# A change to a kernel

A Trainium2 kernel in Tile for eight cores. Each change is traced through the code before it is run; then its result is given, and at the end why.

## The inputs

From the reference program:

~~~python
D_MODEL = 1024
BATCH = 1
SEQ = 2048
DEPTH = 1
HEAD_DIM = 64
D_MIX = D_MODEL
D_ATTN = D_MIX // 2
D_SGU = D_MIX - D_ATTN
N_ATTN_HEADS = D_ATTN // HEAD_DIM
N_SGU_GROUPS = D_SGU // HEAD_DIM
SGU_GROUP_DIM = D_SGU // N_SGU_GROUPS
D_IN_PROJ = 3 * D_ATTN + 2 * D_SGU
DILATED_BRANCHES = ((128, 1), (512, 4), (2048, 16))
SGU_CHUNK = 128
D_FF = 4 * D_MODEL
N_REL_BUCKETS = 32
REL_MAX_DISTANCE = 1024
RMS_EPS = 1e-6
LN_EPS = 1e-5
NEG_INF = -1e30
kernel_name = "hymba_dilated_attn_gmlp_sandwich"
_drawn_inputs = setup_float32
def setup_float32(seed: int = 0) -> dict:
    key = jax.random.key(0)
    ks = jax.random.split(key, 16)
    f32 = jnp.float32
    def nrm(k, shape, scale):
        return jax.random.normal(k, shape, f32) * scale
    def gain(k, shape):
        return 1.0 + 0.05 * jax.random.normal(k, shape, f32)
    return {
        "x": jax.random.normal(ks[0], (BATCH, SEQ, D_MODEL), f32),
        "g_pre_mix": gain(ks[1], (DEPTH, D_MODEL)),
        "w_in": nrm(ks[2], (DEPTH, D_MODEL, D_IN_PROJ), D_MODEL ** -0.5),
        "sgu_ln_g": gain(ks[3], (DEPTH, D_SGU)),
        "sgu_ln_b": nrm(ks[4], (DEPTH, D_SGU), 0.02),
        "sgu_w": nrm(ks[5], (DEPTH, N_SGU_GROUPS, SGU_CHUNK, SGU_CHUNK), SGU_CHUNK ** -0.5),
        "sgu_b": gain(ks[6], (DEPTH, N_SGU_GROUPS, SGU_CHUNK)),
        "w_out": nrm(ks[7], (DEPTH, D_MIX, D_MODEL), D_MIX ** -0.5),
        "g_post_mix": gain(ks[8], (DEPTH, D_MODEL)),
        "g_pre_ffn": gain(ks[9], (DEPTH, D_MODEL)),
        "w_ff1": nrm(ks[10], (DEPTH, D_MODEL, D_FF), D_MODEL ** -0.5),
        "w_ff2": nrm(ks[11], (DEPTH, D_FF, D_MODEL), D_FF ** -0.5),
        "g_post_ffn": gain(ks[12], (DEPTH, D_MODEL)),
        "rel_bias": nrm(ks[13], (N_REL_BUCKETS, N_ATTN_HEADS), 0.5),
    }
def setup_float32(seed=0):
    import zlib
    import numpy as np
    out = dict(_drawn_inputs(seed))
    spreads = {}
    factors = {'sgu_ln_b': 5.746}
    for name, (base, spread) in spreads.items():
        noise = np.random.default_rng([zlib.crc32(name.encode()), seed]).standard_normal(out[name].shape)
        drawn = base * np.exp(spread * noise) if base else spread * noise
        out[name] = __import__('jax').numpy.asarray(drawn.astype(out[name].dtype))
    for name, factor in factors.items():
        out[name] = (out[name] * factor).astype(out[name].dtype)
    return out
def setup_inputs():
    return {k: jnp.asarray(v).astype(jnp.bfloat16) for k, v in setup_float32(0).items()}
~~~

## The kernel

This version passes the check below.

~~~python
import math
import ml_dtypes
import numpy as np
import concourse.bass as bass
from concourse import mybir
from concourse.libnrt import PhysicalAddress, get_fabric
from concourse.replica_groups import logical_to_physical_core_id
BF = mybir.dt.bfloat16
F32 = mybir.dt.float32
I32 = mybir.dt.int32
AF = mybir.ActivationFunctionType
OP = mybir.AluOpType
AX = mybir.AxisListType
ET = mybir.EngineType
SYNC = mybir.DependencyInfo(mybir.DependencyClass.Sync, mybir.DependencyReason.DATA)
NOSYNC = mybir.DependencyInfo(mybir.DependencyClass.NoSync, mybir.DependencyReason.DATA)
G = [list(range(8))]
NEG = -1e30
DILS = (1, 4, 16)
VB = 384
def input_shard_spec():
    seq = ("core_a", "core_b", "hbm")
    return {"x": (None, seq, None), "rel_bias": (None, seq)}
def _bucket(rel):
    n = np.abs(rel)
    nf = np.maximum(n, 1).astype(np.float32)
    large = 8 + (np.log(nf / np.float32(8)) / np.float32(math.log(128.0)) * np.float32(8)).astype(np.int32)
    large = np.minimum(large, 15)
    return np.where(rel > 0, 16, 0) + np.where(n < 8, n, large)
def _onehot():
    oh = np.zeros((32, 2, 3, 129), np.float32)
    for b, d in enumerate(DILS):
        for s in range(2):
            oh[_bucket(np.arange(-64, 65) * (d if s else -d)), s, b, np.arange(129)] = 1.0
    return oh.reshape(32, 774).astype(ml_dtypes.bfloat16)
def kernel(tc, ins, outs):
    nc = tc.nc
    with tc.manual_schedule(engines={ET.PE, ET.SP, ET.DVE, ET.Activation, ET.Pool}):
        _body(tc, nc, ins, outs)
def _body(tc, nc, ins, outs):
    x = ins["x"][0]
    w_in = ins["w_in"][0].rearrange("(k p) c -> p k c", p=128)
    w_out = ins["w_out"][0].rearrange("(k p) c -> p k c", p=128)
    w1 = ins["w_ff1"][0].rearrange("(k p) c -> p k c", p=128)
    w2 = ins["w_ff2"][0].rearrange("(k p) c -> p k c", p=128)
    out = outs[0][0].rearrange("(r i p) c -> p i r c", p=128, i=2)
    onehot_d = nc.inline_tensor(_onehot(), name="onehot_c")
    fvec = nc.dram_tensor("fvec", [3, VB], BF)
    mscr = nc.dram_tensor("mscr", [3, 2048], F32)
    with tc.sbuf_pool(name="pers", bufs=1) as P, tc.sbuf_pool(name="wts", bufs=14) as W, \
            tc.psum_pool(name="ps", bufs=4) as PS:
        att = tc.sbuf_pool(name="att", bufs=1)
        A = att.__enter__()
        xt = P.tile([128, 2, 1024], BF, name="xt")
        graw = [P.tile([8, 128], BF, name=f"graw{z}") for z in range(2)]
        xv = x.rearrange("(i p) c -> p i c", p=128)
        nc.sync.dma_start(out=xt[:, 0, :], in_=xv[:, 0, :])
        nc.scalar.dma_start(out=graw[0][:], in_=ins["g_pre_mix"][0].rearrange("(k p) -> k p", p=128))
        ident = P.tile([128, 128], BF, name="ident")
        nc.gpsimd.memset(ident[:], 0.0)
        nc.gpsimd.affine_select(out=ident[:], in_=ident[:], compare_op=OP.not_equal, fill=1.0, base=0,
                                pattern=[[-1, 128]], channel_multiplier=1)
        nc.sync.dma_start(out=xt[:, 1, :], in_=xv[:, 1, :])
        def wtile(src, name, shape=(128, 8, 512), after=None):
            t = W.tile(list(shape), BF, name=name, tag="w")
            d = nc.sync.dma_start(out=t[:], in_=src)
            if after is not None:
                tc.add_manual_dep(d.ins, after.ins.name, SYNC, reason="pace")
            return t
        wq = W.tile([128, 8, 512], BF, name="wq", tag="w")
        for z in range(4):
            nc.sync.dma_start(out=wq[:, 2 * z:2 * z + 2, :], in_=w_in[:, 2 * z:2 * z + 2, 0:512])
        wk = W.tile([128, 8, 512], BF, name="wk", tag="w")
        for z in range(2):
            for y in range(2):
                nc.sync.dma_start(out=wk[:, 4 * y:4 * y + 4, 256 * z:256 * z + 256],
                                  in_=w_in[:, 4 * y:4 * y + 4, 512 + 256 * z:768 + 256 * z])
            if z == 0:
                nc.sync.dma_start(out=graw[1][:], in_=ins["g_pre_ffn"][0].rearrange("(k p) -> k p", p=128))
                onehot = A.tile([32, 774], BF, name="onehot", tag="vg", bufs=2)
                nc.sync.dma_start(out=onehot[:], in_=onehot_d[:, :])
                rb = P.tile([32, 1], BF, name="rb")
                nc.sync.dma_start(out=rb[:], in_=ins["rel_bias"][:, :])
                rbrow = P.tile([1, 32], BF, name="rbrow")
                nc.sync.dma_start(out=rbrow[:], in_=ins["rel_bias"][:, :].rearrange("n o -> o n"))
        wv = W.tile([128, 8, 512], BF, name="wv", tag="w")
        for z in range(2):
            nc.sync.dma_start(out=wv[:, :, 256 * z:256 * z + 256], in_=w_in[:, :, 1024 + 256 * z:1280 + 256 * z])
        mhalf = P.tile([128, 1], F32, name="mhalf")
        nc.vector.memset(mhalf[:], -0.5)
        eps = P.tile([128, 1], F32, name="eps")
        nc.vector.memset(eps[:], 1e-6)
        warm = P.tile([128, 1], F32, name="warm")
        nc.scalar.activation(warm[:], mhalf[:], AF.Gelu_apprx_tanh)
        fvs = []
        for z in range(2):
            fv = A.tile([1, 3, VB], BF, name="fv", tag="fv", bufs=2)
            nc.gpsimd.memset(fv[:], NEG)
            fvs.append(fv)
        wz = A.tile([128, 512], BF, name="wz", tag="pT", bufs=6)
        nc.vector.memset(wz[:], 0.0)
        wp = PS.tile([128, 512], F32, name="warm_ps", tag="o")
        for _ in range(5):
            nc.tensor.matmul(wp[:], wz[:, 0:128], wz[:], start=True, stop=True)
        ones = P.tile([128, 128], F32, name="ones")
        nc.gpsimd.memset(ones[:], 1.0)
        flip = P.tile([128, 128], BF, name="flip")
        nc.gpsimd.memset(flip[:], 0.0)
        nc.gpsimd.affine_select(out=flip[:], in_=flip[:], compare_op=OP.not_equal, fill=1.0, base=-127,
                                pattern=[[1, 128]], channel_multiplier=1)
        half = P.tile([128, 2], BF, name="half")
        nc.gpsimd.memset(half[:], 0.0)
        nc.gpsimd.memset(half[0:64, 0:1], 1.0)
        nc.gpsimd.memset(half[64:128, 1:2], 1.0)
        def bank(tag, name, dt=F32):
            return PS.tile([128, 512 if dt == F32 else 1024], dt, name=name, tag=tag)
        def st(name, n=1):
            return P.tile([128, n], F32, name=name, tag="small", bufs=32)
        def rstd_of(ssq, d, eps, name, scale=None):
            m = st(name + "m")
            nc.vector.tensor_scalar(m[:], ssq, 1.0 / d if scale is None else scale, eps, OP.mult, OP.add)
            r = st(name + "r")
            nc.gpsimd.tensor_tensor(r[:], m[:], mhalf[:], OP.pow)
            return r
        gT = P.tile([128, 16], F32, name="gT")
        def sumsq(src, nm, dve=False):
            sq = P.tile([128, 1024], BF, name=nm + "sq", tag="junk", bufs=2)
            ss = P.tile([128, 1], F32, name=nm + "ss")
            if dve:
                nc.vector.scalar_tensor_tensor(sq[:], src, 1.0, src, OP.mult, OP.mult, accum_out=ss[:])
            else:
                nc.scalar.activation(sq[:], src, AF.Square, accum_out=ss[:])
            return ss
        def transposed(hn, dstT, goff, nm, i, first=1, tag="b", halves=(0, 1)):
            for hf in halves:
                pt = bank(tag, nm + f"pt{hf}", BF)
                for z in range(4):
                    k = 4 * hf + z
                    nc.tensor.transpose(pt[:, z * 128:(z + 1) * 128], hn[:, k * 128:(k + 1) * 128], ident[:])
                for z in range(4):
                    k = 4 * hf + z
                    o = dstT[:, k, i * 128:(i + 1) * 128]
                    if hf == first:
                        nc.scalar.activation(o, pt[:, z * 128:(z + 1) * 128], AF.Copy, scale=gT[:, goff + k:goff + k + 1])
                    else:
                        nc.vector.tensor_scalar(o, pt[:, z * 128:(z + 1) * 128], gT[:, goff + k:goff + k + 1], None, OP.mult)
        sguT = P.tile([128, 4, 256], BF, name="sguT")
        attnT = P.tile([128, 4, 256], BF, name="attnT")
        band = P.tile([128, 3, 256], BF, name="band")
        b1 = P.tile([128, 16, 16], BF, name="b1")
        b4 = P.tile([128, 4, 64], BF, name="b4")
        b16 = P.tile([128, 128], BF, name="b16")
        if True:
            hT = A.tile([128, 8, 256], BF, name="hT")
            qk = A.tile([128, 2, 2048], BF, name="qk")
            nc.gpsimd.memset(qk[64:128, :, :], 0.0)
            def gains(z):
                t = bank("b", f"gT_ps{z}", BF)
                nc.tensor.transpose(t[:, 0:8], graw[z][:], ident[0:8, 0:8])
                nc.vector.tensor_copy(gT[:, 8 * z:8 * z + 8], t[:, 0:8])
            gains(0)
            ks = [(0, 2, 4, 6, 7), (1, 3, 5)]
            banks = ((0, 2), (1, 3, 5), (4, 6, 7))
            pts = []
            def slot(i, k):
                for e, b in enumerate(banks):
                    if k in b:
                        return pts[i][e][:, b.index(k) * 128:b.index(k) * 128 + 128]
            for i in range(2):
                pts.append([bank("oob"[e], f"n{i}pt{e}", BF) for e in range(3)])
                for k in sum(banks, ()):
                    nc.tensor.transpose(slot(i, k), xt[:, i, k * 128:(k + 1) * 128], ident[:])
                for e in range(2):
                    for k in ks[e]:
                        o, src = hT[:, k, i * 128:(i + 1) * 128], slot(i, k)
                        if e:
                            nc.scalar.activation(o, src, AF.Copy, scale=gT[:, k:k + 1])
                        else:
                            nc.vector.tensor_scalar(o, src, gT[:, k:k + 1], None, OP.mult)
            xx = [sumsq(xt[:, 0, :], "n0"), sumsq(xt[:, 1, :], "n1", dve=True)]
            rs = []
            for i in range(2):
                m = st(f"n{i}m")
                nc.vector.tensor_scalar(m[:], xx[i][:], 1.0 / 1024, 1e-6, OP.mult, OP.add)
                r = P.tile([128, 1], F32, name=f"n{i}r")
                nc.gpsimd.tensor_tensor(r[:], m[:], mhalf[:], OP.pow)
                rs.append(r)
            diag = A.tile([128, 256], F32, name="diag", tag="rc", bufs=2)
            rrow = A.tile([128, 256], F32, name="rrow")
            for i in range(2):
                nc.vector.tensor_scalar(diag[:, 128 * i:128 * i + 128], ident[:], rs[i][:], None, OP.mult)
            def row_factors():
                t = bank("o", "rrow_ps")
                nc.tensor.matmul(t[:, 0:256], ones[:], diag[:], start=True, stop=True)
                nc.scalar.activation(rrow[:], t[:, 0:256], AF.Copy)
            sqk = A.tile([64, 8, 2, 256], BF, name="sqk", tag="s8")
            sv = A.tile([64, 8, 256], BF, name="sv", tag="s4")
            vT = A.tile([64, 2048], BF, name="vT", tag="r4")
            vaug = A.tile([128, 3, 16, 128], BF, name="vaug")
            nc.gpsimd.memset(vaug[:, :, :, 64:128], 1.0)
            def proj_q():
                ts = [bank("b", f"pjq{h}") for h in range(2)]
                for k in range(8):
                    for m in range(4):
                        nc.tensor.matmul(ts[m // 2][:, m % 2 * 256:m % 2 * 256 + 256], wq[:, k, m * 128:(m + 1) * 128], hT[:, k, :],
                                         start=(k == 0 and m % 2 == 0), stop=(k == 7), skip_group_check=True)
                bias_vectors()
                row_factors()
                gains(1)
                for h in range(2):
                    evict(0, (2 * h, 2 * h + 1), ts[h])
            def proj(w, which):
                for ms in ((0, 1), (2, 3)) if which != 1 else ((0, 1), (2,), (3,)):
                    t = bank("b", f"pj{which}{ms[0]}")
                    for k0 in (0, 4):
                        for u, m in enumerate(ms):
                            for k in range(k0, k0 + 4):
                                nc.tensor.matmul(t[:, u * 256:(u + 1) * 256], w[:, k, m * 128:(m + 1) * 128], hT[:, k, :],
                                                 start=(k == 0 and u == 0), stop=(k == 7), skip_group_check=True)
                    evict(which, ms, t)
            def evict(which, ms, t):
                n = len(ms)
                for par in range(2):
                    hs = slice(2 * ms[0] + par, 2 * ms[-1] + par + 1, 2)
                    o = sqk[:, hs, which, :] if which < 2 else sv[:, hs, :]
                    ps_ = slice(64 * par, 64 * par + 64)
                    nc.vector.scalar_tensor_tensor(o, t[ps_, 0:256 * n].rearrange("p (u n) -> p u n", u=n), 0.125 if which == 0 else 1.0,
                                                   rrow[ps_, :].unsqueeze(1).broadcast_to([64, n, 256]), OP.mult, OP.mult)
            def bias_vectors():
                for z in range(2):
                    t = bank("o", f"fv_ps{z}")
                    nc.tensor.matmul(t[0:1, 0:387], rb[:], onehot[:, 387 * z:387 * z + 387], start=True, stop=True)
                    nc.vector.tensor_copy(fvs[z][:, :, 127:256], t[0:1, 0:387].rearrange("p (b n) -> p b n", b=3))
                for b in range(3):
                    a = fvs[0][0:1, b, 0:256]
                    rows = [list(z) for z in a.ap]
                    nc.gpsimd.dma_start(out=band[:, b, :], in_=bass.AP(a.tensor, a.offset, [rows[0], [1, 128], [1, 256]]))
                nc.gpsimd.dma_start(out=fvec[:, :].unsqueeze(0), in_=fvs[1][:])
            proj_q()
            proj(wk, 1)
            qkr = qk[0:64].rearrange("p i (r f) -> p i r f", r=8)
            with tc.collective(replica_groups=G, shared_outs=[qkr, vT[:]], sems=2) as cc:
                inc = cc.remote_dma_broadcast_einops(qkr, sqk[:], remote_sem=cc.sems[0],
                                                     rearrange="R p S i f -> S p i R f")
                wzv = W.tile([128, 8, 512], BF, name="wzv", tag="w")
                for z in range(2):
                    nc.sync.dma_start(out=wzv[:, 4 * z:4 * z + 4, :], in_=w_in[:, 4 * z:4 * z + 4, 2048:2560])
                wzu = W.tile([128, 8, 512], BF, name="wzu", tag="w")
                nc.sync.dma_start(out=wzu[:, :, 0:256], in_=w_in[:, :, 1536:1792])
                proj(wv, 2)
                cc.wait_inc(cc.sems[0], inc, acquire=[qkr])
                inc2 = cc.remote_dma_broadcast_einops(vT[:].rearrange("p (r f) -> p r f", r=8), sv[:],
                                                      remote_sem=cc.sems[1], rearrange="R p S f -> S p R f")
                trig = cc.last_trigger
                cc.wait_inc(cc.sems[1], inc2, acquire=[vT[:]])
            wsraw = A.tile([128, 8, 128], BF, name="wsraw")
            d = nc.sync.dma_start(out=wsraw[:], in_=ins["sgu_w"][0].rearrange("g t s -> t g s"))
            tc.add_manual_dep(d.ins, trig.ins.name, SYNC, reason="pace")
            lng = A.tile([128, 512], BF, name="lng")
            nc.sync.dma_start(out=lng[:], in_=ins["sgu_ln_g"][0].partition_broadcast(128))
            lnb = A.tile([128, 512], BF, name="lnb")
            nc.sync.dma_start(out=lnb[:], in_=ins["sgu_ln_b"][0].partition_broadcast(128))
            bst = A.tile([128, 4, 128], BF, name="bst")
            sb4 = ins["sgu_b"][0].rearrange("(p h) t -> h p t", h=2)
            for h in range(2):
                nc.sync.dma_start(out=bst[64 * h:64 * h + 64, :, :], in_=sb4[h].partition_broadcast(64))
            gpm = P.tile([128, 1024], BF, name="gpm")
            gpf = P.tile([128, 1024], BF, name="gpf")
            nc.sync.dma_start(out=wzu[:, :, 256:512], in_=w_in[:, :, 1792:2048])
            wo = [None, None]
            wo[1] = wtile(w_out[:, 4:8, :], "wo1", (128, 4, 1024))
            wo[0] = wtile(w_out[:, 0:4, :], "wo0", (128, 4, 1024))
            nc.sync.dma_start(out=gpm[:], in_=ins["g_post_mix"][0].partition_broadcast(128))
            w1t = [wtile(w1[:, :, 512 * j:512 * j + 512], f"w1_{j}") for j in range(2)]
            q, kk = qk[:, 0, :], qk[:, 1, :]
            sq = A.tile([128, 2048], BF, name="sqn", tag="s8")
            nc.scalar.activation(sq[0:64, 0:1024], q[0:64, 0:1024], AF.Square)
            nc.vector.tensor_tensor(sq[64:128, :], kk[0:64, :], kk[0:64, :], OP.mult)
            nc.vector.tensor_tensor(sq[0:64, 1024:2048], q[0:64, 1024:2048], q[0:64, 1024:2048], OP.mult)
            vn = []
            def ln_stats(i):
                bs = st(f"bs{i}", 6)
                nc.vector.bn_stats(bs[:], vgs[i][:])
                mv = st(f"mv{i}", 2)
                nc.vector.bn_aggr(mv[:], bs[:])
                lns.append((mv, rstd_of(mv[:, 1:2], 1, 1e-5, f"ln{i}")))
            def ln_apply(i):
                mv, r = lns[i]
                v = A.tile([128, 512], BF, name=f"vn{i}")
                nc.gpsimd.tensor_scalar(v[:], vgs[i][:], mv[:, 0:1], r[:], OP.subtract, OP.mult)
                nc.gpsimd.tensor_tensor(v[:], v[:], lng[:], OP.mult)
                nc.gpsimd.tensor_tensor(v[:], v[:], lnb[:], OP.add)
                vn.append(v)
            lns = []
            q16 = q.rearrange("p (a r) -> p r a", r=16)
            k16 = kk.rearrange("p (a r) -> p r a", r=16)
            k4 = kk.rearrange("p (l r) -> p r l", r=4)
            qr = q.rearrange("p (a c r) -> p r c a", c=4, r=4)
            v16 = vT[:].rearrange("p (a r) -> p r a", r=16)
            v4 = vT[:].rearrange("p (l r) -> p r l", r=4)
            v1 = vT[:].rearrange("p (j i) -> p j i", j=16)
            def vtrans(b, act=False):
                t = bank("o" if act else "b", f"vt{b}", BF)
                for j in range(16):
                    src = v1[:, j, :] if b == 0 else v16[:, j, :] if b == 2 else v4[:, j // 4, 128 * (j % 4):128 * (j % 4) + 128]
                    nc.tensor.transpose(t[:, 64 * j:64 * j + 64], src, ident[0:64, 0:64])
                o, src = vaug[:, b, :, 0:64], t[:].rearrange("p (j d) -> p j d", d=64)
                if act:
                    nc.scalar.activation(o, src, AF.Copy)
                else:
                    nc.vector.tensor_copy(o, src)
            uT = A.tile([128, 4, 256], BF, name="uT")
            vgs = []
            def zv(i):
                t = bank("b", f"zv{i}")
                for k in range(8):
                    nc.tensor.matmul(t[:], hT[:, k, i * 128:(i + 1) * 128], wzv[:, k, :], start=(k == 0), stop=(k == 7))
                vg = A.tile([128, 512], F32, name="vg", tag="vg", bufs=2)
                nc.scalar.activation(vg[:], t[:], AF.Gelu_apprx_tanh, scale=rs[i][:])
                vgs.append(vg)
            zv(0)
            t = bank("o", "bn14")
            nc.tensor.matmul(t[:], flip[:], band[:, 0:2, :], start=True, stop=True)
            t2 = bank("o", "bn16")
            nc.tensor.matmul(t2[:, 0:128], flip[:], band[:, 2, 64:192], start=True, stop=True)
            nc.scalar.activation(b1[:].rearrange("p (r c) a -> p r c a", r=4),
                                 t[:, 0:256].rearrange("p (a c r) -> p r c a", c=4, r=4), AF.Copy)
            nc.scalar.activation(b4[:], t[:, 256:512].rearrange("p (a c) -> p c a", c=4), AF.Copy)
            nc.vector.tensor_copy(b16[:], t2[:, 0:128])
            mx = P.tile([128, 2], BF, name="mxn")
            def norms():
                t = bank("b", "nrm")
                for j in range(16):
                    nc.tensor.matmul(t[:, 2 * j:2 * j + 2], sq[:, 128 * j:128 * j + 128], half[:], start=True, stop=True)
                nc.vector.tensor_reduce(mx[:], t[:, 0:32].rearrange("p (j w) -> p w j", w=2), AX.X, OP.max)
            def zu(pr, between=None):
                t = bank("b", f"zu{pr}")
                for u in range(2):
                    m = 2 * pr + u
                    for k in range(8):
                        nc.tensor.matmul(t[:, u * 256:(u + 1) * 256], wzu[:, k, m * 128:(m + 1) * 128], hT[:, k, :],
                                         start=(k == 0), stop=(k == 7))
                if between:
                    between()
                z = A.tile([128, 2, 256], F32, name="zur", tag="rc", bufs=2)
                nc.vector.tensor_tensor(z[:], t[:].rearrange("p (u n) -> p u n", u=2),
                                        rrow[:].unsqueeze(1).broadcast_to([128, 2, 256]), OP.mult)
                nc.scalar.activation(uT[:, 2 * pr:2 * pr + 2, :], z[:], AF.Gelu_apprx_tanh)
            zu(0, norms)
            ln_stats(0)
            vtrans(0)
            flag = P.tile([1, 1], I32, name="flag")
            m2 = P.tile([1, 4], F32, name="m2")
            nc.vector.tensor_reduce(m2[:, 2:3], rbrow[:], AX.X, OP.max, apply_absolute_value=True)
            t = bank("b", "nrmT", BF)
            for w in range(2):
                nc.tensor.transpose(t[0:1, 128 * w:128 * w + 128], mx[:, w:w + 1], ident[:])
            nc.vector.tensor_reduce(m2[:, 0:2], t[0:1, 0:256].rearrange("p (w n) -> p w n", w=2), AX.X, OP.max)
            nc.vector.tensor_scalar(m2[:, 3:4], m2[:, 0:1], m2[:, 1:2], 900.0, OP.mult, OP.is_gt)
            nc.vector.scalar_tensor_tensor(flag[:], m2[:, 2:3], 8.0, m2[:, 3:4], OP.is_gt, OP.max)
            zv(1)
            nc.scalar.preload_act_table_set("natural_log_exp_and_others")
            ln_apply(0)
            vtrans(1)
            vtrans(2, act=True)
            fl = nc.values_load(flag[0:1, 0:1], engines=[ET.PE, ET.DVE, ET.Pool])
            with tc.If(fl > 0):
                bn = A.tile([128, 3, 256], BF, name="bn", tag="rc", bufs=2)
                nc.gpsimd.dma_start(out=bn[:], in_=bass.AP(fvec, 0, [[1, 128], [VB, 3], [1, 256]]))
                mst = A.tile([128, 3, 16], F32, name="mst", tag="rc", bufs=2)
                q1 = q.rearrange("p (j i) -> p j i", j=16)
                q4 = q.rearrange("p (l r) -> p r l", r=4)
                def maxes(qs, ks, bias, width, o, nm):
                    t = bank("b", nm)
                    n = len(qs)
                    tv = t[:].rearrange("p (u w) -> p u w", u=n)[:, :, 0:width]
                    for u in range(n):
                        nc.tensor.matmul(tv[:, u, :], qs[u], ks[u], start=(u == 0), stop=False, skip_group_check=True)
                    for u, bt in enumerate(bias):
                        nc.tensor.matmul(tv if len(bias) == 1 else tv[:, u, :], flip[:], bt, start=False, stop=True,
                                         skip_group_check=True)
                    nc.vector.tensor_reduce(o, tv, AX.X, OP.max)
                def pairs(qv, kv, nt, b, j0):
                    L = 128 * nt
                    for j in range(1, nt - 1, 2):
                        maxes([qv(j), qv(j + 1)], [kv[:, 128 * z - 64:128 * z + 192] for z in (j, j + 1)],
                              [bn[:, b, :].unsqueeze(1).broadcast_to([128, 2, 256])], 256, mst[:, b, j0 + j:j0 + j + 2],
                              f"mp{b}_{j0}_{j}")
                    maxes([qv(0), qv(nt - 1)], [kv[:, 0:192], kv[:, L - 192:L]], [bn[:, b, 64:256], bn[:, b, 0:192]], 192,
                          mst[:, b, j0:j0 + nt:nt - 1], f"me{b}_{j0}")
                pairs(lambda j: q1[:, j, :], kk, 16, 0, 0)
                for r4 in range(4):
                    pairs(lambda j: q4[:, r4, 128 * j:128 * j + 128], k4[:, r4, :], 4, 1, 4 * r4)
                    rs = range(4 * r4, 4 * r4 + 4)
                    maxes([q16[:, r, :] for r in rs], [k16[:, r, :] for r in rs],
                          [bn[:, 2, 64:192].unsqueeze(1).broadcast_to([128, 4, 128])], 128, mst[:, 2, 4 * r4:4 * r4 + 4], f"m16_{r4}")
                wr = [mscr[0].rearrange("(j i) -> i j", j=16), mscr[1].rearrange("(j i r) -> i r j", r=4, j=4),
                      mscr[2].rearrange("(i j) -> i j", j=16)]
                for b in range(3):
                    src = mst[:, b, :] if b != 1 else mst[:, 1, :].rearrange("p (r j) -> p r j", r=4)
                    nc.gpsimd.dma_start(out=wr[b], in_=src)
                m3 = A.tile([128, 3, 128], F32, name="m3", tag="rc", bufs=2)
                for b in range(3):
                    nc.gpsimd.dma_start(out=m3[64:80, b, :], in_=mscr[b].rearrange("(a r) -> r a", r=16))
                mj = A.tile([128, 128], BF, name="mj", tag="rc", bufs=2)
                rr = slice(64, 80)
                nc.vector.tensor_tensor(m3[rr, 0], m3[rr, 0], m3[rr, 1], OP.max)
                nc.vector.tensor_tensor(mj[rr], m3[rr, 0], m3[rr, 2], OP.max)
                nc.vector.tensor_tensor(q[rr].rearrange("p (a r) -> p a r", r=16),
                                        mj[rr].unsqueeze(2).broadcast_to([16, 128, 16]),
                                        ident[rr, 64:80].unsqueeze(1).broadcast_to([16, 128, 16]), OP.mult)
                nc.vector.memset(kk[rr], -1.0)
            so = A.tile([64, 8, 256], BF, name="so", tag="s4")
            so_t = so[:].rearrange("p s (a c r) -> p r c s a", c=4, r=4)
            o_ps = [bank("o", f"o{r}") for r in range(4)]
            ov = [o[:].rearrange("p (c a) -> p c a", c=4) for o in o_ps]
            def scores(parts, n, name, dve=False):
                t = bank("b", name)
                for z, (ks, qs, c0, shp, bt) in enumerate(parts):
                    o = t[:, c0:c0 + int(np.prod(shp))]
                    if len(shp) == 2:
                        o = o.rearrange("p (c a) -> p c a", c=shp[0])
                    elif len(shp) == 3:
                        o = o.rearrange("p (r c a) -> p r c a", r=shp[0], c=shp[1])
                    nc.tensor.matmul(o, ks, qs, start=(z == 0), stop=dve, skip_group_check=True)
                for z, (ks, qs, c0, shp, bt) in enumerate(parts):
                    if bt is None:
                        continue
                    m = int(np.prod(bt.shape[1:]))
                    if not dve:
                        nc.tensor.matmul(t[:, c0:c0 + m], ident[:], bt, start=False, stop=True, skip_group_check=True)
                    else:
                        tv = t[:, c0:c0 + m].rearrange("p (u a) -> p u a", u=bt.shape[1])
                        nc.vector.tensor_tensor(tv, tv, bt, OP.add)
                p = A.tile([128, 512], BF, name="p_" + name, tag="pT", bufs=6)
                nc.scalar.activation(p[:, 0:n], t[:, 0:n], AF.Exp)
                return p
            def task1(jp):
                parts, pv, c0 = [], [], 0
                for j in (2 * jp, 2 * jp + 1):
                    lo, hi = max(0, 8 * j - 4), min(128, 8 * j + 12)
                    wl, m = lo - (8 * j - 4), hi - lo
                    parts.append((kk[:, 128 * j:128 * j + 128], qr[:, :, :, lo:hi], c0, (4, 4, m), b1[:, :, wl:wl + m]))
                    pv.append((j, lo, hi, c0, 16 * m))
                    c0 += 16 * m
                if 0 < jp < 7:
                    both = b1[:].rearrange("p c a -> p (c a)").unsqueeze(1).broadcast_to([128, 2, 256])
                    parts = [parts[0][:4] + (both,), parts[1][:4] + (None,)]
                p = scores(parts, c0, f"s1_{jp}", dve=jp in (1, 3, 5))
                def emit():
                    for j, lo, hi, s0, n in pv:
                        for r4 in range(4):
                            nc.tensor.matmul(ov[r4][:, :, lo:hi], vaug[:, 0, j, :],
                                             p[:, s0 + n // 4 * r4:s0 + n // 4 * (r4 + 1)].rearrange("p (c a) -> p c a", c=4),
                                             start=(j == 0), stop=False, skip_group_check=True)
                return emit
            def task16(r4):
                parts = [(k16[:, 4 * c + r4, :], q16[:, 4 * c + r4, :], 128 * c, (128,),
                          b16[:].unsqueeze(1).broadcast_to([128, 4, 128]) if c == 0 else None) for c in range(4)]
                p = scores(parts, 512, f"s16_{r4}", dve=True)
                def emit():
                    for c in range(4):
                        nc.tensor.matmul(o_ps[r4][:, 128 * c:128 * c + 128], vaug[:, 2, 4 * c + r4, :],
                                         p[:, 128 * c:128 * c + 128], start=False, stop=False, skip_group_check=True)
                return emit
            def task4(r4, jp):
                parts, pv, c0 = [], [], 0
                for j in (2 * jp, 2 * jp + 1):
                    lo, hi = max(0, 32 * j - 16), min(128, 32 * j + 48)
                    wl, m = lo - (32 * j - 16), hi - lo
                    parts.append((k4[:, r4, 128 * j:128 * j + 128], qr[:, r4, :, lo:hi], c0, (4, m), b4[:, :, wl:wl + m]))
                    pv.append((j, lo, hi, c0, 4 * m))
                    c0 += 4 * m
                p = scores(parts, c0, f"s4_{r4}{jp}", dve=(r4 == 0))
                def emit():
                    for j, lo, hi, s0, n in pv:
                        nc.tensor.matmul(ov[r4][:, :, lo:hi], vaug[:, 1, 4 * r4 + j, :],
                                         p[:, s0:s0 + n].rearrange("p (c a) -> p c a", c=4),
                                         start=False, stop=(j == 3), skip_group_check=True)
                    if jp == 1:
                        rc = A.tile([64, 512], F32, name=f"rc{r4}", tag="rc", bufs=2)
                        cols = [(0, 2), (2, 4)] if r4 == 3 else [(0, 4)]
                        for a, b in cols:
                            nc.scalar.activation(rc[:, 128 * a:128 * b], o_ps[r4][64:128, 128 * a:128 * b], AF.Ln)
                        for a, b in cols:
                            nc.scalar.activation(rc[:, 128 * a:128 * b], rc[:, 128 * a:128 * b], AF.Exp, scale=-1.0)
                        for a, b in cols:
                            nc.vector.tensor_tensor(so_t[:, r4, a:b], o_ps[r4][0:64, 128 * a:128 * b].rearrange("p (c s a) -> p c s a", c=b - a, s=8),
                                                    rc[:, 128 * a:128 * b].rearrange("p (c s a) -> p c s a", c=b - a, s=8), OP.mult)
                return emit
            tasks = [(task1, (jp,)) for jp in range(8)]
            for r4 in range(4):
                tasks += [(task16, (r4,)), (task4, (r4, 0)), (task4, (r4, 1))]
            tasks.insert(4, tasks.pop(8))
            mxs = A.tile([128, 4, 256], BF, name="mxs")
            def ws_transpose():
                wsT = A.tile([128, 8, 128], BF, name="wsT")
                t = bank("b", "wsT_ps", BF)
                for g in range(8):
                    nc.tensor.transpose(t[:, g * 128:(g + 1) * 128], wsraw[:, g, :], ident[:])
                nc.vector.tensor_copy(wsT[:].rearrange("p g t -> p (g t)"), t[:])
                return wsT
            def mixing(i, tag):
                ts = slice(i * 128, (i + 1) * 128)
                for pr in range(2):
                    t = bank(tag, f"mx{i}{pr}")
                    for u in range(2):
                        p = 2 * pr + u
                        nc.tensor.matmul(t[:, u * 256:(u + 1) * 256], vn[i][:, p * 128:(p + 1) * 128],
                                         wsT[:, 2 * p:2 * p + 2, :], start=True, stop=True)
                    tv = t[:].rearrange("p (u h n) -> p h u n", u=2, h=2)
                    for h in range(2):
                        hs = slice(64 * h, 64 * h + 64)
                        nc.vector.tensor_tensor(mxs[hs, 2 * pr:2 * pr + 2, ts], tv[hs, h], bst[hs, 2 * pr:2 * pr + 2, :], OP.add)
                nc.vector.tensor_tensor(sguT[:, 0:2, ts], mxs[:, 0:2, ts], uT[:, 0:2, ts], OP.mult)
            pend = []
            for n, (f, a) in enumerate(tasks):
                if n == 9:
                    ln_stats(1)
                    ln_apply(1)
                if n == 14:
                    wsT = ws_transpose()
                if n == 16:
                    mixing(0, "b")
                if n == 18:
                    mixing(1, "b")
                pend.append(f(*a))
                if n >= 3:
                    pend.pop(0)()
            for e in pend:
                e()
            ra = A.tile([64, 8, 256], BF, name="ra", tag="r4")
            with tc.collective(replica_groups=G, shared_outs=[ra[:]], sems=1) as cc:
                inc = cc.remote_dma_broadcast_einops(ra[:], so[:], remote_sem=cc.sems[0], rearrange="R p S f -> S p R f")
                trig = cc.last_trigger
                cc.wait_inc(cc.sems[0], inc, acquire=[ra[:]])
            w1t += [wtile(w1[:, :, 512 * j:512 * j + 512], f"w1_{j}", after=trig if j == 2 else None) for j in range(2, 8)]
            nc.sync.dma_start(out=gpf[:], in_=ins["g_post_ffn"][0].partition_broadcast(128))
            zu(1)
            nc.vector.tensor_tensor(sguT[:, 2:4], mxs[:, 2:4], uT[:, 2:4], OP.mult)
            nc.vector.tensor_copy(attnT[0:64], ra[:, 0:8:2, :])
            nc.vector.tensor_copy(attnT[64:128], ra[:, 1:8:2, :])
        att.__exit__(None, None, None)
        w2t = [wtile(w2[:, 4 * j:4 * j + 4, :], f"w2_{j}", (128, 4, 1024)) for j in range(8)]
        with tc.sbuf_pool(name="ffn", bufs=1, reuse_waits="tile") as F:
            x1 = F.tile([128, 2, 1024], BF, name="x1")
            h2T = F.tile([128, 8, 256], BF, name="h2T")
            def times(bank_, g, h, nm):
                y = F.tile([128, 512], BF, name=nm + "y", tag="y", bufs=4)
                nc.vector.tensor_tensor(y[:], bank_[:], g[:, 512 * h:512 * h + 512], OP.mult)
                return y
            def squares(banks, g, nm, scale=None):
                ss = st(nm + "ss", 2)
                ys = []
                for h in range(2):
                    sq = P.tile([128, 1024], BF, name=nm + "sq", tag="junk", bufs=2)
                    nc.scalar.activation(sq[:, 0:512], banks[h][:], AF.Square, accum_out=ss[:, h:h + 1])
                    if h == 0:
                        ys.append(times(banks[h], g, h, nm))
                s1 = st(nm + "s1")
                nc.vector.tensor_tensor(s1[:], ss[:, 0:1], ss[:, 1:2], OP.add)
                r = rstd_ln(s1[:], nm, 1.0 / 1024 if scale is None else scale)
                ys.append(times(banks[1], g, 1, nm))
                return r, ys
            def residual(r, ys, res, dst, nm):
                for h in range(2):
                    cs = slice(512 * h, 512 * h + 512)
                    nc.vector.scalar_tensor_tensor(dst[:, cs], ys[h][:], r[:], res[:, cs], OP.mult, OP.add)
            nc.scalar.preload_act_table_set("natural_log_exp_and_others")
            def rstd_ln(ssq, nm, scale):
                lr = st(nm + "l")
                nc.scalar.activation(lr[:], ssq, AF.Ln, scale=scale, bias=eps[:])
                r = st(nm + "r")
                nc.scalar.activation(r[:], lr[:], AF.Exp, scale=-0.5)
                return r
            mb = [[bank("b", f"mo{i}{h}") for h in range(2)] for i in range(2)]
            fhs = [F.tile([128, 32, 128], BF, name="fh", tag="fh", bufs=2) for _ in range(2)]
            def ff1(i, cs):
                for c4 in cs:
                    t = bank("b", f"f1_{i}{c4}")
                    for k0, k1 in ((0, 4), (4, 8)) if i + c4 == 0 else ((0, 8),):
                        for u in range(4):
                            for k in range(k0, k1):
                                nc.tensor.matmul(t[:, u * 128:(u + 1) * 128], w1t[c4][:, k, u * 128:(u + 1) * 128],
                                                 h2T[:, k, i * 128:(i + 1) * 128], start=(k == 0 and u == 0), stop=(k == 7),
                                                 skip_group_check=True)
                    rl = F.tile([128, 512], F32, name="rl", tag="rl", bufs=2)
                    nc.vector.tensor_scalar(rl[:], t[:], 0.0, None, OP.max)
                    nc.scalar.activation(fhs[i][:, 4 * c4:4 * c4 + 4, :].rearrange("p u n -> p (u n)"), rl[:], AF.Square)
            def post_mix(i):
                r, ys = squares(mb[i], gpm, f"pm{i}")
                residual(r, ys, xt[:, i, :], x1[:, i, :], f"pm{i}")
            def row_factor(i):
                sq = P.tile([128, 1024], BF, name=f"xq{i}", tag="junk", bufs=2)
                ss = st(f"xs{i}")
                nc.scalar.activation(sq[:], x1[:, i, :], AF.Square, accum_out=ss[:])
                m = st(f"xm{i}")
                nc.vector.tensor_scalar(m[:], ss[:], 1.0 / 1024, 1e-6, OP.mult, OP.add)
                rf = P.tile([128, 2], F32, name=f"rf{i}")
                nc.vector.reciprocal(rf[:, 0:1], m[:])
                nc.vector.scalar_tensor_tensor(rf[:, 1:2], rf[:, 0:1], 1.0 / 1024, rf[:, 0:1], OP.mult, OP.mult)
                return rf
            def mix_parts(steps):
                for i, ks, hs in steps:
                    for h in hs:
                        for k in ks:
                            src = sguT if k >= 4 else attnT
                            nc.tensor.matmul(mb[i][h][:], src[:, k % 4, i * 128:(i + 1) * 128],
                                             wo[k // 4][:, k % 4, 512 * h:512 * h + 512], start=(k == 4), stop=(k == 3))
            mix_parts([(0, (4, 5), (0, 1)), (1, (4, 5), (0, 1)), (0, (6, 7), (0, 1)), (0, (0, 1, 2, 3), (0, 1))])
            post_mix(0)
            mix_parts([(1, (6, 7), (0, 1)), (1, (0, 1, 2, 3), (0,)), (1, (0,), (1,))])
            transposed(x1[:, 0, :], h2T, 8, "m0", 0, 0, "o", (0,))
            mix_parts([(1, (1, 2), (1,))])
            transposed(x1[:, 0, :], h2T, 8, "m0", 0, 0, "o", (1,))
            mix_parts([(1, (3,), (1,))])
            post_mix(1)
            ff1(0, (0, 1))
            transposed(x1[:, 1, :], h2T, 8, "m1", 1, 0, "o")
            ff1(0, (2,))
            rfs = [row_factor(i) for i in range(2)]
            parts = [(0, 64, 2), (64, 32, 4), (96, 32, 4)]
            res, gpr, rfr, pair = [], [], [], {}
            for p, (t0, n, g) in enumerate(parts):
                w = 1024 // g
                xr = F.tile([128, w], BF, name=f"xr{p}")
                fr = F.tile([128, 2], F32, name=f"fr{p}")
                gp = F.tile([128, w], BF, name=f"gp{p}") if p < 2 else gpr[1]
                for z in range(g):
                    zs = slice(n * z, n * z + n)
                    nc.gpsimd.dma_start(out=xr[zs, :], in_=x1[t0:t0 + n, 1, w * z:w * z + w])
                    nc.gpsimd.dma_start(out=fr[zs, :], in_=rfs[1][t0:t0 + n, :])
                    if p < 2:
                        nc.gpsimd.dma_start(out=gp[zs, :], in_=ins["g_post_ffn"][0][w * z:w * z + w].partition_broadcast(n))
                res.append(xr)
                gpr.append(gp)
                rfr.append(fr)
            pair[2] = F.tile([128, 128], F32, name="pair2")
            nc.gpsimd.tensor_tensor(pair[2][:, 0:64], ident[:, 0:64], ident[:, 64:128], OP.add)
            nc.gpsimd.tensor_copy(pair[2][:, 64:128], pair[2][:, 0:64])
            pair[4] = F.tile([128, 128], F32, name="pair4")
            nc.gpsimd.tensor_tensor(pair[4][:, 0:32], pair[2][:, 0:32], pair[2][:, 32:64], OP.add)
            for z in range(1, 4):
                nc.gpsimd.tensor_copy(pair[4][:, 32 * z:32 * z + 32], pair[4][:, 0:32])
            ff1(0, range(3, 8))
            gps = F.tile([128, 1024], F32, name="gps")
            nc.vector.tensor_scalar(gps[:], gpf[:], rfs[0][:, 0:1], None, OP.mult)
            ff1(1, range(8))
            gprs = []
            for p, (t0, n, g) in enumerate(parts):
                gs = F.tile([128, 1024 // g], F32, name=f"gs{p}")
                nc.vector.tensor_scalar(gs[:], gpr[p][:], rfr[p][:, 0:1], None, OP.mult)
                gprs.append(gs)
            fab = get_fabric()
            gas = [W.tile([128, 8, 512], BF, name=f"ga{j}", tag="w") for j in range(4)]
            pieces = [[(gas[0][:], 0, 512), (gas[1][:], 512, 1024)], [(gas[2][:], 0, 512)],
                      [(gas[3][:, :, 0:256], 0, 256)], [(gas[3][:, :, 256:512], 0, 256)]]
            with tc.collective(replica_groups=G, shared_outs=[g[:] for g in gas], sems=5) as cc:
                def to_rank0(j, y2, base):
                    for arm in tc.SwitchCoreId([ET.Pool], n=128):
                        me = arm.logical % 8
                        pa = PhysicalAddress.from_phys(logical_to_physical_core_id(arm.logical - me, arm.node_id_4), node_id=arm.node_id_4)
                        m = fab.get_dma_mask(arm.pa.rid, int(arm.pa.se_id), pa.rid, int(pa.se_id))
                        for p, (dst, a, b) in enumerate(pieces[j]):
                            cc.remote_dma(dst[:, me, :], y2[:, a:b], remote_sem=cc.sems[base + p], pid=pa.pnc,
                                          routing_id=pa.rid, dma_engine_mask=m)
                    for p, (dst, a, b) in enumerate(pieces[j]):
                        for arm in tc.SwitchCoreId([ET.Pool, ET.SP], n=128):
                            if arm.logical % 8 == 0:
                                cc.wait_inc(cc.sems[base + p], 16 * 4 + 8 * 4, acquire=[dst])
                                if j == 0:
                                    nc.sync.dma_start(out=out[:, 0, :, a:b], in_=dst)
                                    continue
                                t0, n, g = parts[j - 1]
                                ob = outs[0][0].rearrange("(r i b t) (z c) -> i b z t r c", r=8, i=2, t=n, z=g)
                                for z in range(g):
                                    nc.sync.dma_start(out=ob[1, t0 // n, z], in_=dst[n * z:n * z + n])
                fb = [bank("o", f"f2_0{h}") for h in range(2)]
                for h in range(2):
                    for f in range(32):
                        nc.tensor.matmul(fb[h][:], fhs[0][:, f, :], w2t[f // 4][:, f % 4, 512 * h:512 * h + 512],
                                         start=(f == 0), stop=(f == 31))
                y2 = F.tile([128, 1024], BF, name="y2", tag="y2", bufs=1)
                rf, yf = squares(fb, gps, "pf0", rfs[0][:, 1:2])
                residual(rf, yf, x1[:, 0, :], y2[:], "pf0")
                to_rank0(0, y2, 0)
                def finish(p, fb, ss):
                    g = parts[p][2]
                    w = 1024 // g
                    sp = bank("b", f"sp{p}")
                    nc.tensor.matmul(sp[:, 0:1], pair[g][:], ss[:], start=True, stop=True)
                    y = F.tile([128, 512], BF, name=f"yb{p}", tag="y", bufs=4)
                    nc.vector.tensor_tensor(y[:, 0:w], fb[:, 0:w], gprs[p][:], OP.mult)
                    r = rstd_ln(sp[:, 0:1], f"pb{p}", rfr[p][:, 1:2])
                    y3 = F.tile([128, 512], BF, name=f"y3{p}", tag="y3", bufs=2)
                    nc.vector.scalar_tensor_tensor(y3[:, 0:w], y[:, 0:w], r[:], res[p][:], OP.mult, OP.add)
                    to_rank0(1 + p, y3, 2 + p)
                late = None
                for p, (t0, n, g) in enumerate(parts):
                    w = 1024 // g
                    fb = bank("o", f"f2_1{p}")
                    for f in range(32):
                        if f == 8 and late is not None:
                            finish(*late)
                        for z in range(g):
                            nc.tensor.matmul(fb[n * z:n * z + n, 0:w], fhs[1][:, f, t0:t0 + n],
                                             w2t[f // 4][:, f % 4, w * z:w * z + w],
                                             start=(f == 0), stop=(f == 31), skip_group_check=True)
                    ss = st(f"pb{p}")
                    sq = P.tile([128, 1024], BF, name=f"pbq{p}", tag="junk", bufs=2)
                    nc.scalar.activation(sq[:, 0:w], fb[:, 0:w], AF.Square, accum_out=ss[:])
                    late = (p, fb, ss)
                finish(*late)
~~~

## The check

Each version is built for the chip and then run in the instruction-level simulator with its race detector on. The run must end, and the outputs must be finite and agree with the reference within bounds. A version can fail by a data race, a semaphore race, a deadlock, NaN or inf, wrong values, a read of memory that it has not written, or a refusal by the build. The simulator fills memory that was never written with NaN and refuses most reads of bytes that still belong to an earlier tile. Tile gives a tile its slot at its first write; tiles of one tag take their slots in the order in which the code first writes them, while other ready work may be reordered; a deadlock over slots is found when the kernel is built.

## Change 1, to the kernel above

~~~diff
--- before.py
+++ after.py
@@ -484,9 +484,11 @@
                             nc.scalar.activation(rc[:, 128 * a:128 * b], o_ps[r4][64:128, 128 * a:128 * b], AF.Ln)
                         for a, b in cols:
                             nc.scalar.activation(rc[:, 128 * a:128 * b], rc[:, 128 * a:128 * b], AF.Exp, scale=-1.0)
-                        for a, b in cols:
-                            nc.vector.tensor_tensor(so_t[:, r4, a:b], o_ps[r4][0:64, 128 * a:128 * b].rearrange("p (c s a) -> p c s a", c=b - a, s=8),
+                        def scale():
+                            for a, b in cols:
+                                nc.vector.tensor_tensor(so_t[:, r4, a:b], o_ps[r4][0:64, 128 * a:128 * b].rearrange("p (c s a) -> p c s a", c=b - a, s=8),
                                                     rc[:, 128 * a:128 * b].rearrange("p (c s a) -> p c s a", c=b - a, s=8), OP.mult)
+                        return scale
                 return emit
             tasks = [(task1, (jp,)) for jp in range(8)]
             for r4 in range(4):
@@ -513,22 +515,27 @@
                         hs = slice(64 * h, 64 * h + 64)
                         nc.vector.tensor_tensor(mxs[hs, 2 * pr:2 * pr + 2, ts], tv[hs, h], bst[hs, 2 * pr:2 * pr + 2, :], OP.add)
                 nc.vector.tensor_tensor(sguT[:, 0:2, ts], mxs[:, 0:2, ts], uT[:, 0:2, ts], OP.mult)
-            pend = []
+            pend, late = [], None
             for n, (f, a) in enumerate(tasks):
                 if n == 9:
                     ln_stats(1)
                     ln_apply(1)
-                if n == 14:
+                if n == 10:
                     wsT = ws_transpose()
-                if n == 16:
+                if n == 12:
                     mixing(0, "b")
-                if n == 18:
+                if n == 17:
                     mixing(1, "b")
                 pend.append(f(*a))
+                if late:
+                    late()
+                    late = None
                 if n >= 3:
-                    pend.pop(0)()
+                    late = pend.pop(0)()
             for e in pend:
-                e()
+                late = e()
+                if late:
+                    late()
             ra = A.tile([64, 8, 256], BF, name="ra", tag="r4")
             with tc.collective(replica_groups=G, shared_outs=[ra[:]], sems=1) as cc:
                 inc = cc.remote_dma_broadcast_einops(ra[:], so[:], remote_sem=cc.sems[0], rearrange="R p S f -> S p R f")
~~~

### Trace

1. Hunks in order.
 - Hunk 1: in `task4`'s `emit`, the final multiply into `so_t[:, r4, a:b]` moves into a closure `scale`, returned when `jp == 1`. It touches the `o_ps[r4]` banks (tag "o"), `rc` (tag "rc", 2 slots) and `so` (tag "s4").
 - Hunk 2a: `late` is added; `ws_transpose` moves from n 14 to 10, `mixing(0)` from 16 to 12, `mixing(1)` from 18 to 17. These touch tag "b" banks, `wsT`, `mxs` and `sguT`.
 - Hunk 2b: each trip calls `late` after the new task's scores, then stores the popped emit's return value in `late`.
 - Hunk 2c: the drain loop runs `late = e()` and calls it if it is set.

2. Task order. The list starts as eight task1, then per r4 (task16, task4 jp 0, task4 jp 1). `tasks.insert(4, tasks.pop(8))` moves task16(0) to index 4. The result is: 0-3 task1(0-3); 4 task16(0); 5-8 task1(4-7); 9 task4(0,0); 10 task4(0,1); 11 task16(1); 12 task4(1,0); 13 task4(1,1); 14 task16(2); 15 task4(2,0); 16 task4(2,1); 17 task16(3); 18 task4(3,0); 19 task4(3,1). There are 20 tasks, n = 0..19.

3. Hunk 1, the closure's names. Does `scale` see the right `rc`, `cols` and `r4`? `rc` and `cols` are locals of that call of `emit`, and `r4` is a local of that call of `task4`, so a late call keeps its own values. For r4 = 3 `cols` has two ranges; otherwise one. Operands are unchanged from the line before: one PSUM input `o_ps[r4][0:64]`, one SBUF input `rc`, output in SBUF. The operand legality is therefore unaltered, and only when the call happens matters.

4. Hunk 2a, `ws_transpose` at n = 10. It reads `wsraw`, loaded by the DMA traced before the task loop, and `ident`. It writes a "b" bank as bf16, 8 x 128 = 1024 elements, the 2 KiB of one bank, and copies to `wsT`. `wsT` is set in `_body` at n = 10, ahead of its first use in `mixing(0)` at n = 12.

5. `mixing(0, "b")` at n = 12 reads `vn[0]`, appended by `ln_apply(0)` before the loop; `wsT` from n = 10; `bst` from its DMAs; and `uT[:, 0:2]`, written by `zu(0)`. `mixing(1)` at n = 17 reads `vn[1]`, appended by `ln_apply(1)` at n = 9. Each producer stands ahead in program order, and Tile supplies the cross-engine waits. The "b" banks rotate through 4 buffers: each mixing bank is filled by PE and read by DVE, and the DVE adds need no later PE work. No cycle appears here.

6. Hunk 2b, first trips. At n = 0, 1, 2 `pend` grows to 3 and `late` is None. At n = 3 task 3 is appended, task 0's emit runs, and task1's emit returns None. So trip n runs the emit of task n-3.

7. Middle trip. At n = 13, emit 10 = task4(0,1) runs: PE finishes `o_ps[0]`, ACT does Ln and Exp into rc0, and `late` becomes scale(0). At n = 14 task16(2)'s scores are traced, then `late()` writes `so_t[:, 0]`, then `late = None`, then emit 11 (task16(1)) returns None.
 At n = 16, emit 13 = task4(1,1) gives scale(1). At n = 17 `mixing(1)` is traced, task16(3)'s scores are traced, and `late()` writes `so_t[:, 1]`. Emit 14 then returns None.

8. Could the deferral deadlock slots? rc0 is read by scale(0) at n = 14 and rc1 is allocated at n = 16, so two "rc" slots hold. On DVE, scale(0) follows the adds of task16(2). Those adds wait on PE scores, which need "b" banks freed by ACT's Exp of earlier tasks or by the DVE adds of `mixing(0)`, which are traced ahead. Nothing ahead of scale(0) on DVE needs `so` or rc0's slot. ACT's Ln and Exp come ahead of task 14's `p` Exp. The order is acyclic.

9. Last trips. At n = 18, `late` is None on entry; emit 15 = task4(2,0) has jp = 0 and returns None. At n = 19, `pend.append(f(*a))` adds task 19, `if late:` is false, and `late = pend.pop(0)()` runs emit 16 = task4(2,1). With jp = 1 this returns scale(2). The loop ends with `late` = scale(2), uncalled, and `pend` = [17, 18, 19].

10. Hunk 2c: does anything call scale(2)? The drain's first line is `late = e()`, with e = emit 17 = task16(3), which returns None. That assignment replaces scale(2) before any call. Then emit 18 returns None, and emit 19 = task4(3,1) returns scale(3), which is called. Between the two loops stands no `late()`. The next use of the name is `late = None` in the FFN section. So scale(2) is never issued: r4 = 0, 1 and 3 are written, and r4 = 2 is not.

11. Consequence. `so_t = so[:].rearrange("p s (a c r) -> p r c s a", c=4, r=4)`: index r = 2 covers columns 16a + 4c + 2 of every s, a quarter of `so` in all 64 partitions. No other line writes `so`. Next, `cc.remote_dma_broadcast_einops(ra[:], so[:], ...)` reads all of `so[:]`.

12. What do those bytes hold? `so` uses tag "s4" in pool A with bufs 1, and so does `sv`, at [64, 8, 256] bf16, the same size. `sv` was fully written by `evict(2, ...)`. The unwritten quarter therefore still carries `sv`'s bytes, which belong to an earlier tile. The simulator refuses such a read, so the send of `so` stops there. Had the read been let through, finite v values in attention outputs would differ from the reference; the refusal comes ahead of that.

13. Other effects of the missing call: rc2 has its Ln write and Exp read, so its slot releases. `o_ps[2]` is last read by Ln and also releases. The later `zur` in `zu(1)` and the "o" banks of the FFN get their slots, so no hang is added.

14. Weighing. The moved mixing and the in-loop deferral close. The lost scale(2) is certain on every schedule, since it follows from Python control flow. The first event it meets is the broadcast's read of `so` bytes left from `sv`. Forecast: the version fails by a read of memory that still holds another tile's data; wrong values are the lesser alternative.

Verdict before the run: it reads memory that it has not written, or goes out of bounds (chance of passing: 2 in 100).

### Result

The version read memory that it had not written, or went out of bounds.

~~~text
concourse.bass_interp.WorkerFailure: Worker process crashed during simulation: 7 (exit code 1)
Worker 7 raised RuntimeError: Attempt to read data for sbuf tensor so_691 (id: 77) accessed memory that's potentially conflicting with
- sv_238 (line 197, id: 45)
~~~

## Trying a fix

Steps 10 to 12 found this fault. On worker 7, `so_691` (id 77) is `so`, unwritten where `scale` for r4 = 2 was dropped; `sv_238` (line 197, id 45) is `sv`, the earlier tile of tag "s4". The pending `late` must run before the drain overwrites it.

~~~diff
--- before.py
+++ after.py
@@ -533,4 +533,6 @@
                 if n >= 3:
                     late = pend.pop(0)()
+            if late:
+                late()
             for e in pend:
                 late = e()
~~~

With the call between the loops, all four r4 slices of `so` are written before the broadcast reads it. The multiply of r4 = 2 comes before `rc3` is allocated, and at most two `rc` tiles are live. The moved `ws_transpose` and `mixing` calls keep their producers ahead of them. The remaining risk is a second fault in those moves that the refused read hid, which looks small. Chance of passing: 94 in 100.

The patched version passed the check.

The pass confirms that the two added lines cure the fault: every slice of `so` is written before the send, with values within bounds, and the moved `ws_transpose` and `mixing` calls passed with them. No run tested those moves alone, and the patched version was not run on a chip. The patch gives up no deferral, as no task's scores are left to put ahead of the multiply, and no other closure is dropped.

## Why change 1 failed

The rule that stops the run is the check's own: most reads of bytes that still belong to an earlier tile are refused, and the broadcast's read of `so` is one of them. Before the change, `emit` issued the multiply itself, so no caller could drop it.

A chip would be harmed as well: no instruction that writes those columns is issued, so projected v values would be sent as attention output and the result would be wrong (not run).

The trace in hindsight. The forecast was right, for the right cause. Steps 9, 10 and 12 decided it, and they hold: the closure is pending when the loop ends, the drain's first assignment replaces it, and the bytes below are an earlier tile's.

The patched version's pass agrees, for the checker, with steps 4 to 8 on the earlier `ws_transpose` and `mixing` and the deferred multiplies: it shows no race or deadlock there. Steps 5 and 8 rested on slot reasoning without a full walk of every "b" and "o" bank.

To carry over. When a loop is changed to hold a returned closure for one trip, follow the holding variable past the last trip and through the first assignment of the drain loop, and check that each piece of the output tile still gets its write.
